# A change to a kernel

A Trainium2 kernel in raw Bass. Each change is traced through the code before it is run; then its result is given, and at the end why.

## The inputs

From the reference program:

~~~python
D_MODEL = 1024
BATCH = 1
SEQ = 256
DEPTH = 2
HEAD_DIM = 64
MIX_WIDTH = D_MODEL
MOBA_HEADS = 6
MLSTM_HEADS = 4
SWA_Q_HEADS = 6
SWA_KV_HEADS = 2
MOBA_WIDTH = MOBA_HEADS * HEAD_DIM
MLSTM_WIDTH = MLSTM_HEADS * HEAD_DIM
SWA_Q_WIDTH = SWA_Q_HEADS * HEAD_DIM
SWA_KV_WIDTH = SWA_KV_HEADS * HEAD_DIM
MOBA_BLOCK = 256
MOBA_TOPK = 3
MOBA_Q_CHUNK = 64
MLSTM_CHUNK = 64
CONV_WIDTH = 4
SWA_WINDOW = 128
ROPE_THETA = 10000.0
D_FF = 4 * D_MODEL
NORM_EPS = 1e-6
IN_SPLITS = (MOBA_WIDTH, MOBA_WIDTH, MOBA_WIDTH, SWA_Q_WIDTH, SWA_KV_WIDTH, SWA_KV_WIDTH, 2 * MLSTM_WIDTH, MLSTM_WIDTH, MLSTM_WIDTH, MLSTM_HEADS, MLSTM_HEADS)
IN_WIDTH = sum(IN_SPLITS)
RET_HEADS = D_MODEL // 128
RET_QK_DIM = 64
RET_V_DIM = 128
RET_QK = RET_HEADS * RET_QK_DIM
RET_V = RET_HEADS * RET_V_DIM
CHUNK = 128
ROPE_BASE = 10000.0
POOL_WINDOWS = (2, 4, 8, 16)
POOL_GROUPS = len(POOL_WINDOWS)
POOL_DIM = D_MODEL // 2
POOL_GROUP_DIM = POOL_DIM // POOL_GROUPS
N_BRANCH = 2
N_MOD = 6
def setup_inputs(seed=0):
    out = dict(first_inputs(seed))
    for name, value in second_inputs(seed + 1).items():
        if name != "x":
            out[name + "_2"] = value
    return out
def setup_inputs(seed=0):
    import zlib
    import numpy as np
    out = dict(_drawn_inputs(seed))
    spreads = {}
    factors = {'conv_b': 4.173,
     'igate_b': 35.783,
     'mlstm_norm': 4.624,
     'moba_q_norm': 8.0,
     'moba_k_norm': 8.0,
     'swa_q_norm': 8.0,
     'swa_k_norm': 8.0,
     'swa_sinks': 3.728,
     'b_ada_2': 8.0,
     'norm1_2': 8.0,
     'pool_scale_2': 6.306,
     'norm2_2': 8.0,
     'final_norm_2': 8.151}
    for name, (base, spread) in spreads.items():
        noise = np.random.default_rng([zlib.crc32(name.encode()), seed]).standard_normal(out[name].shape)
        drawn = base * np.exp(spread * noise) if base else spread * noise
        out[name] = __import__('jax').numpy.asarray(drawn.astype(out[name].dtype))
    for name, factor in factors.items():
        out[name] = (out[name] * factor).astype(out[name].dtype)
    return out
~~~

## The kernel

This version passes the check below. Parts that the changes do not touch are left out, as marked.

~~~python
from contextlib import ExitStack
import concourse.bass as bass
from concourse import mybir
F32 = mybir.dt.float32
F32R = mybir.dt.float32r
ACT = mybir.ActivationFunctionType
ALU = mybir.AluOpType
AX = mybir.AxisListType.X
ds = bass.ds
P = 128
D = 1024
S = 256
KT = D // P
LAYERS = 2
# ... lines 15 to 34 left out
MOD = 6 * KT
# ... lines 36 to 39 left out
FFN = [(kind, u) for u in range(22) for kind in "GP"]
def ffo_runs(d):
    runs, f = [], 8 * d
    while f < 8 * d + 8:
        n, k = divmod(f, 22)
        count = min(22 - k, 8 * d + 8 - f)
        runs.append((f - 8 * d, n, k, count))
        f += count
    return runs
FFO_END = [(22 * (n + 1) + 7) // 8 - 1 for n in range(KT)]
FFO_WHOLE = [22 * (n + 1) % 8 == 0 for n in range(KT)]
ADA_UNITS = 4
ADA_PLAN = {
    ("A", 0): (0, 7, lambda q: 4 + q * 28 // 24 if q < 24 else 32 + (q - 24) * 25 // 32),
    ("A", 1): (7, 7, lambda q: 4 + q * 28 // 24 if q < 24 else 32 + (q - 24) * 25 // 32),
    ("P", 0): (14, 2, None),
    ("F", 0): (16, 4, lambda q: 5 + q * 52 // 32),
    ("P", 1): (20, 2, None),
    ("F", 1): (22, 2, lambda q: 6 + 2 * q),
}
P_LOADS = (3, 4, 5, 12, 13, 16, 18, 22)
def ada_loads(stage):
    g0, n, at = ADA_PLAN[stage]
    if stage[0] == "P":
        return [(p, g0 * ADA_UNITS + i) for i, p in enumerate(P_LOADS)]
    return [(NS + i if i < 3 else at(2 * i - 5) + 1 + NS, g0 * ADA_UNITS + i) for i in range(n * ADA_UNITS)]
def ada_tiles(stage):
    g0, n, at = ADA_PLAN[stage]
    beside = {}
    for q in range(8 * n):
        beside.setdefault(at(q), []).append(8 * g0 + q)
    return beside
# ... lines 72 to 82 stand in the diff
V_LN1, V_LN2, V_N1, V_N2, V_FIN, V_C, V_CONVB, V_PSC, V_CONVW = 0, 16, 32, 48, 64, 72, 80, 88, 96
V_BADA, V_MLN, V_HN = 128, 224, 228
VECS = 236
K_ID, K_ONE, K_BLK, K_COS, K_SIN = 0, 128, 256, 384, 640
K_MT, K_SEL, K_PAIR = 896, 1152, 1664
K_DEC, K_CNT = 896, 2944
NCON = 3008
N_MASK, N_DEC, NCONST = 1920, 2688, 4800
def shape_constants():
    import numpy as np
    f = np.float32
    c = np.zeros((P, NCONST), f)
    p = np.arange(P)
    t = np.arange(S)
    c[:, K_ID:K_ID + P] = np.eye(P, dtype=f)
    c[:, K_ONE:K_ONE + P] = 1.0
    c[:, K_BLK:K_BLK + P] = (p[:, None] // HD == p[None, :] // HD)
    inv = f(10000.0) ** (-np.arange(0, HD, 2, dtype=f) / f(HD))
    ang = t.astype(f)[None, :] * inv[p % (HD // 2)][:, None]
    c[:, K_COS:K_COS + S] = np.cos(ang)
    c[:, K_SIN:K_SIN + S] = np.sin(ang) * np.where(p % HD < HD // 2, f(-1.0), f(1.0))[:, None]
    q1 = p[:, None] + P
    c[:, N_MASK:N_MASK + P] = np.where(p[None, :] <= p[:, None], 0.0, -BIG)
    c[:, N_MASK + P:N_MASK + 3 * P] = np.where(t[None, :] <= q1, 0.0, -BIG)
    c[:, N_MASK + 384:N_MASK + 384 + P] = c[:, N_MASK:N_MASK + P]
    c[:, N_MASK + 384 + P:N_MASK + 384 + 3 * P] = np.where((t[None, :] <= q1) & (q1 - t[None, :] < P), 0.0, -BIG)
    c[:, K_MT:K_MT + S] = np.where(t[None, :] >= p[:, None], 0.0, BIG)
    for h in range(4):
        c[h, K_SEL + h * P:K_SEL + (h + 1) * P] = 1.0
        c[h, K_PAIR + h * HD:K_PAIR + (h + 1) * HD] = 1.0
    for h in range(8):
        g = np.log1p(-(f(2.0) ** (f(-5.0) - f(h))))
# ... lines 115 to 130 left out
def program(nc, consts, x, ln1, w_in, conv_w, conv_b, igate_b, fgate_b, mlstm_norm, moba_q_norm, moba_k_norm,
# ... lines 132 to 135 left out
    with ctx:
        def sb(name, shape, dt=F32, stack=ctx):
            return stack.enter_context(nc.sbuf_tensor(name, shape, dt))
        def sem(name):
            return ctx.enter_context(nc.semaphore(name))
        with ExitStack() as landing:
            raw = sb("raw", [P, NS, KT, P], F32, landing)
        w_lo = sb("w_lo", [P, NS, KT, P], F32R)
        w_hi = sb("w_hi", [P, NS, KT, P], F32R)
        con = sb("con", [P, NCON])
        with ExitStack() as mask_landing:
            mask_raw = sb("mask_raw", [P, 768], F32, mask_landing)
        masks = sb("masks", [P, 768], F32R)
        ident_r = sb("ident_r", [P, P], F32R)
        xT = sb("xT", [P, KT, S])
        h2 = sb("h2", [P, KT, 2, W], F32R)
        with ExitStack() as beside_y:
            ada = sb("ada", [P, 3, 2, ADA_GROUP], F32, beside_y)
            ada_acc = sb("ada_acc", [P, 2, ADA_GROUP], F32, beside_y)
        y2 = sb("y2", [P, KT, 2, S], F32R)
        sqt = sb("sqt", [P, 2, 2, S])
        ssq = sb("ssq", [P, 2, S])
        rstd = sb("rstd", [P, W])
        var = sb("var", [P, S])
        rs_tmp = sb("rs_tmp", [P, S])
        rstd2 = sb("rstd2", [P, S])
        vecT = sb("vecT", [P, VECS])
        modT = sb("modT", [P, LAYERS * MOD])
        nx = sb("nx", [P, LAYERS, KT])
        nx2 = sb("nx2", [P, LAYERS, KT])
        gate_b = sb("gate_b", [4, 4])
        sinkrow = sb("sinkrow", [1, 12])
        sink = sb("sink", [P, 12])
        negsink = sb("negsink", [P, 12])
# ... lines 170 to 176 stand in the diff
        with ExitStack() as mlp:
            u2 = sb("u2", [P, MLP_UP, 2, S], F32R, mlp)
            ru = sb("ru", [P, 2, 2 * S], F32, mlp)
        with ExitStack() as ffn:
            sb("under_gt", [P, 22 * 2 * S], F32, ffn)
            gt = sb("gt", [P, 2, W], F32, ffn)
            upv = sb("upv", [P, 2, W], F32, ffn)
        with ExitStack() as ends:
            xtok = sb("xtok", [P, 2, D], F32, ends)
            rows = sb("rows", [P, 2, P], F32, ends)
        with ExitStack() as last:
            sb("under_hf", [P, 22 * 2 * S + 4 * W], F32, last)
            hf = sb("hf", [P, KT, S], F32, last)
        with ExitStack() as mix_a:
            proj = sb("proj", [P, 22, S], F32, mix_a)
            with ExitStack() as first_steps:
                gi = sb("gi", [4, S], F32, first_steps)
                gf = sb("gf", [4, S], F32, first_steps)
                g_a = sb("g_a", [4, S], F32, first_steps)
                g_F = sb("g_F", [4, S], F32, first_steps)
            rot = sb("rot", [P, 2, 512], F32, mix_a)
            g_u = sb("g_u", [4, S], F32, mix_a)
            g_M = sb("g_M", [4, S], F32, mix_a)
            g_G = sb("g_G", [4, S], F32, mix_a)
            g_E = sb("g_E", [4, S], F32, mix_a)
            ones4 = sb("ones4", [4, S], F32, mix_a)
            vtok = sb("vtok", [P, 3, 4, P], F32, mix_a)
            skswap = sb("skswap", [P, S], F32, mix_a)
            rv = sb("rv", [P, 2, 512], F32, mix_a)
            rr = sb("rr", [P, 2, 512], F32, mix_a)
            seed2 = sb("seed2", [P, 512], F32, mix_a)
            sqq = sb("sqq", [P, 512], F32, mix_a)
# ... lines 209 to 244 left out
        vec = lambda at: vecT[:, at:at + 1]
# ... lines 246 to 249 left out
        mod_of = lambda l, at, n=1: modT[:, l * MOD + at:l * MOD + at + n]
        acc = ctx.enter_context(nc.psum_tensor("acc", [P, 4, 512], F32))
        mx = ctx.enter_context(nc.psum_tensor("mx", [P, 4, 512], F32))
# ... lines 253 to 263 left out
        ada_sum = sem("ada_sum"); ada_row = sem("ada_row"); ada_col = sem("ada_col"); ada_out = sem("ada_out")
# ... lines 265 to 321 left out
        def _(sp):
# ... lines 323 to 348 left out
            for l in range(LAYERS):
                i = a0[l]
                e0 = l * A_PROJ
                pending = ada_loads(("A", l))
# ... lines 353 to 393 left out
            for l in range(LAYERS):
# ... lines 395 to 421 left out
                pending = ada_loads(("F", l))
# ... lines 423 to 425 left out
                for d in range(22):
                    i = b_ffn[l] + FFN_IN + d
                    for n, (at, chunk, k, count) in enumerate(ffo_runs(d)):
                        src = ffo_v[:, l * 22 + k:l * 22 + k + count, chunk * P:(chunk + 1) * P]
                        if n == 0:
                            load(i, raw[:, i % NS, 0:count], src)
                        else:
                            sp.dma_start(raw[:, i % NS, at:at + count], src).then_inc(landed[i % NS], 16)
# ... lines 434 to 458 left out
        def _(act):
# ... lines 460 to 506 left out
            for l in range(LAYERS):
# ... lines 508 to 531 left out
                def conv_silu():
                    act.wait_ge(cv_ready, l + 1)
                    if l == 0:
                        nc.scalar.activation(cact[:], vecT[:, V_C:V_C + KT], ACT.Silu).then_inc(c_silu, 1)
# ... lines 536 to 738 left out
            for l in range(LAYERS):
# ... lines 740 to 765 left out
                def gated_high(q):
                    act.wait_ge(b_gt, l * 4 + q + 1)
                    if q == 0:
                        act.wait_ge(ada_out, (16, 22)[l])
# ... lines 770 to 897 left out
        def _(dve):
# ... lines 899 to 906 left out
            def refine(c, r, x, t):
                c.link(V.tensor_tensor(t, r, r, ALU.mult))
                c.link(V.scalar_tensor_tensor(t, t, -0.5, x, ALU.mult, ALU.mult))
                c.link(V.scalar_tensor_tensor(r, t, 1.5, r, ALU.add, ALU.mult))
# ... lines 911 to 924 left out
            def square_tile(v, k):
                dve.wait_ge(n_sq, N_SQ[v] + k + 1)
                if k >= 2:
                    if k >= 4:
                        dve.wait_ge(n_acc, N_ACC[v] + k - 3)
                    V.tensor_tensor(ssq[:, k % 2], ssq[:, k % 2], sqt[:, k % 2, 0], ALU.add).then_inc(n_acc, 1)
# ... lines 931 to 940 left out
            def norm_squares(v, b):
                dve.wait_ge(n_sq, N_SQ[v] + b + 1)
                if b:
                    if b > 1:
                        dve.wait_ge(n_acc, N_ACC[v] + b - 1)
                    V.tensor_tensor(ssq[:], ssq[:], sqt[:, b % 2], ALU.add).then_inc(n_acc, 1)
            def norm_var(v, width=S):
                dve.wait_ge(n_ss, v + 1)
                V.tensor_scalar(var[:, 0:width], mx[:, 0, 0:width], D * EPS, None, ALU.add).then_inc(n_var, 1)
            def norm_root(v, width=S):
                dve.wait_ge(n_rs, v + 1)
                refine(cn, rstd[:, 0:width], var[:, 0:width], rs_tmp[:, 0:width])
            def norm_rstd(v, width=S):
                norm_var(v, width)
                norm_root(v, width)
            ca = Chain(dve, chain_ada, 0)
            def ada_product(q):
                e, part = divmod(q, 2)
                g, k = divmod(q, 8)
                o = ada_acc[:, 0]
                if q == 0:
                    dve.wait_ge(c_silu, 1)
                if part == 0:
                    dve.wait_ge(ada_landed[e % 3], 16 * (e // 3) + 16)
                w = cact[:, k:k + 1]
                if k == 0:
                    if g >= 1:
                        dve.wait_ge(ada_row, g)
                    ins = V.tensor_scalar(o, ada[:, e % 3, 0], w, None, ALU.mult)
                else:
                    if part == 0:
                        dve.wait_ge(ada_sum, e)
                    else:
                        ca.wait(ca.n)
                    ins = V.scalar_tensor_tensor(o, ada[:, e % 3, part], w, o, ALU.mult, ALU.add)
                if part:
# ... lines 977 to 1001 stand in the diff
                                       ALU.add, ALU.mult).then_inc(nx_ready, 1)
            boot = Chain(dve, chain_boot, 0)
            boot.done(V.memset(head_eps[:], HD * EPS))
            boot.done(V.memset(mean_eps[:], EPS))
            boot.done(V.memset(rstd[:, S:], 1.0))
            def tokens_turned(b):
                dve.wait_ge(boot_t, b + 1 + (b >= 2))
                V.tensor_copy(xT[:, 2 * b:2 * b + 2].rearrange("p k t -> p (k t)"), mx[:, b]).then_inc(x_ready, 2 if b < 3 else 4)
                dve.wait_ge(x_ready, (2, 0, 4, 8)[b])
            def rest_of_vectors():
                dve.wait_ge(boot_t, 6)
                boot.done(V.tensor_reduce(ada_fold[:], ident.rearrange("p (a k) -> p k a", a=4), AX, ALU.add))
                boot.done(V.tensor_scalar(vecT[:, V_LN2:V_C], acc[:, 3, V_LN2:V_C], float(D) ** 0.5, None, ALU.mult))
                V.tensor_copy(vecT[:, V_C:P], acc[:, 3, V_C:P]).then_inc(vec_ready, 1)
                boot.done(V.tensor_copy(vecT[:, P:V_MLN], acc[:, 3, P:V_MLN]))
                boot.done(V.tensor_scalar(vecT[:, V_MLN:VECS], acc[:, 3, V_MLN:VECS], float(HD) ** 0.5, None, ALU.mult))
                boot.link(V.tensor_copy(sink[:], acc[:, 3, 256:268]))
                boot.link(V.tensor_scalar(negsink[:], sink[:], -1.0, None, ALU.mult))
                dve.wait_ge(s_small, 48)
            tokens_turned(0)
            dve.wait_ge(boot_t, 3)
            V.tensor_scalar(vecT[:, 0:V_LN2], acc[:, 3, 256:256 + V_LN2], float(D) ** 0.5, None, ALU.mult).then_inc(vec_ready, 1)
            dve.wait_ge(vec_ready, 1)
            tokens_turned(2)
            tokens_turned(3)
            low_tile(0, 0, ln1_of(0))
            low_tile(0, 1, ln1_of(0))
            lo_upto(0)
            dve.wait_ge(x_second, 1)
            for k in range(2, KT):
                low_tile(0, k, ln1_of(0))
# ... lines 1033 to 1035 left out
            for l in range(LAYERS):
# ... lines 1037 to 1045 left out
                def gates_biased():
                    c.wait(c.n)
                    c.done(V.tensor_scalar(gi[:], gi[:], gate_b[:, l:l + 1], None, ALU.add))
                    c.link(V.tensor_scalar(gf[:], gf[:], gate_b[:, 2 + l:3 + l], None, ALU.add))
                    V.scalar_tensor_tensor(g_a[:], gf[:], -1.0, gf[:], ALU.mult, ALU.min).then_inc(f_abs, 1)
                    dve.wait_ge(f_abs, l + 1)
                def gate_maxima():
                    dve.wait_ge(f_ln, l + 1)
                    c.link(V.scalar_tensor_tensor(gf[:], gf[:], 0.0, g_a[:], ALU.min, ALU.subtract))
                    c.link(V.tensor_tensor_scan(g_F[:], ones4[:], gf[:], 0.0, ALU.mult, ALU.add))
# ... lines 1056 to 1058 left out
                    V.tensor_tensor(g_G[:], g_F[:], g_M[:], ALU.add).then_inc(f_G, 1)
# ... lines 1060 to 1071 left out
                def convolve(j):
                    for k in range(4):
# ... lines 1074 to 1078 left out
                        ins = V.scalar_tensor_tensor(cv[:, k, j:], src[:, 0:S - j], vec(V_CONVW + l * 16 + (3 - j) * 4 + k), cv[:, k, j:],
                                                     ALU.mult, ALU.add)
# ... lines 1081 to 1088 left out
                def head_norm(g):
# ... lines 1090 to 1092 left out
                    c.link(V.scalar_tensor_tensor(r, seed2[:], 1.5, r, ALU.add, ALU.mult))
# ... lines 1094 to 1098 left out
                def rope(g):
# ... lines 1100 to 1105 left out
                    V.tensor_tensor(pair, pair, r3, ALU.add).then_inc(qk_rope, 1)
                    dve.wait_ge(qk_rope, l * 5 + g + 1)
                def arguments(h):
# ... lines 1109 to 1114 left out
                    V.scalar_tensor_tensor(marg[:, i, 0:S], mbc[:, h], nucol[:, h:h + 1], con[:, K_MT:K_MT + S],
                                           ALU.add, ALU.add)
                    V.scalar_tensor_tensor(marg[:, i, S:384], mbc[:, h, P:S], nucol[:, 4 + h:5 + h], con[:, K_MT:K_MT + P],
                                           ALU.add, ALU.add).then_inc(ml_arg, 1)
# ... lines 1119 to 1135 left out
                def ml_variance():
                    dve.wait_ge(ml_ss, l + 1)
                    V.scalar_tensor_tensor(m_v, m_d, HD * EPS, mx[:, 0], ALU.mult, ALU.add).then_inc(ml_v, 1)
# ... lines 1139 to 1165 left out
                def probabilities(j):
                    i = j % 2
                    dve.wait_ge(at_e, l * 6 + j + 1)
                    if PAIRS[j] >= 3:
                        c.link(V.tensor_tensor(st_den[:, i], st_den[:, i], st_es[:, i], ALU.add))
# ... lines 1171 to 1182 left out
                def residual(b):
# ... lines 1184 to 1188 left out
                    V.tensor_tensor(pair, acc[:, b].rearrange("p (c t) -> p c t", c=2), pair, ALU.add).then_inc(x_ready, 2)
# ... lines 1190 to 1315 left out
                ada_beside = beside(("A", l))
                for j in range(MLP_UP // 2):
# ... lines 1318 to 1323 left out
                    V.tensor_tensor(ru[:, j % 2].rearrange("p (c t) -> p c t", c=2), acc[:, b:b + 2, 0:S], sqt[:, 0],
                                    ALU.add).then_inc(u_pos, 1)
# ... lines 1326 to 1337 left out
                for d in range(32):
# ... lines 1339 to 1345 left out
                    if s == 3:
# ... lines 1347 to 1351 left out
                        c.link(V.tensor_tensor(t, mx[:, 1 + n % 3, 0:S], sqt[:, n % 2, 1], ALU.add))
                        c.link(V.tensor_tensor(t, t, rstd2[:], ALU.mult))
                        V.tensor_tensor(xT[:, n], t, xT[:, n], ALU.add).then_inc(x_ready, 1)
# ... lines 1355 to 1359 left out
            for l in range(LAYERS):
# ... lines 1361 to 1367 left out
                def rope2(g):
# ... lines 1369 to 1374 left out
                    V.tensor_tensor(pair, pair, r3, ALU.add).then_inc(b_rope, 1)
# ... lines 1376 to 1385 left out
                def gated(q):
# ... lines 1387 to 1390 left out
                    c.link(V.scalar_tensor_tensor(rb[:], b_tmp[:], 1.5, rb[:], ALU.add, ALU.mult))
# ... lines 1392 to 1399 left out
                def pooled(g):
# ... lines 1401 to 1403 left out
                    for n in range(g + 1):
                        a, b = n % 2, 1 - n % 2
                        step = 1 << n
                        c.link(V.tensor_tensor(pad[:, b, 16:], pad[:, a, 16:], pad[:, a, 16 - step:16 + S - step], ALU.add))
# ... lines 1408 to 1426 left out
                def pool_merged(j):
# ... lines 1428 to 1433 left out
                    V.tensor_tensor(ap2, ap2, ar2, ALU.add).then_inc(b_ap, 1)
# ... lines 1435 to 1441 left out
                def norm_gain2():
                    dve.wait_ge(ada_out, (16, 22)[l])
                    V.scalar_tensor_tensor(nx2[:, l], mod_of(l, 4 * KT, KT), 1.0, vecT[:, V_N2 + l * KT:V_N2 + (l + 1) * KT],
                                           ALU.add, ALU.mult).then_inc(nx_ready, 1)
                    dve.wait_ge(nx_ready, (2, 4)[l])
                def residual2(j):
                    dve.wait_ge(slab_used, b_out0[l] + j + 1)
                    V.scalar_tensor_tensor(xT[:, j], acc[:, j % 4, 0:S], mod_of(l, 2 * KT + j), xT[:, j],
                                           ALU.mult, ALU.add).then_inc(x_ready, 1)
                    dve.wait_ge(x_ready, 8 * v + j + 1)
                g0 = ADA_PLAN["P", l][0]
                lo_upto(p0 + 2)
                c.done(V.memset(pad[:], 0.0))
                lo_upto(p0 + 5)
                norm_var(l * 2 + 4)
                lo_upto(p0 + 6)
                norm_root(l * 2 + 4)
                ada_product(8 * g0 + 0)
                to_sbuf(0, 1, 2)
                ada_product(8 * g0 + 1)
                ada_product(8 * g0 + 2)
                lo_upto(p0 + 8)
                ada_product(8 * g0 + 3)
                lo_upto(p0 + 9)
                to_sbuf(3, 4)
                lo_upto(p0 + 10)
                ada_product(8 * g0 + 4)
                to_sbuf(5, 6)
                rope2(0)
                lo_upto(p0 + 11)
                to_sbuf(7)
                ada_product(8 * g0 + 5)
                ada_product(8 * g0 + 6)
# ... lines 1475 to 1481 stand in the diff
                rope2(2)
                to_sbuf(11, 12)
                ada_product(8 * g0 + 8)
                to_sbuf(13)
                ada_product(8 * g0 + 9)
                lo_upto(p0 + 18)
                to_sbuf(14)
                ada_product(8 * g0 + 10)
                lo_upto(p0 + 20)
                rope2(3)
                to_sbuf(15, 16)
                lo_upto(p0 + 21)
                ada_product(8 * g0 + 11)
                to_sbuf(17)
                decayed(0)
                lo_upto(p0 + 22)
                ada_product(8 * g0 + 12)
                lo_upto(p0 + 24)
                to_sbuf(18, 19)
                lo_upto(p0 + 27)
                to_sbuf(20)
                ada_product(8 * g0 + 13)
# ... lines 1504 to 1514 stand in the diff
                decayed(2)
                decayed(3)
                lo_upto(p0 + 31)
                to_sbuf(26)
                pooled(0)
                to_sbuf(27)
                pooled(1)
                lo_upto(p0 + 32)
                to_sbuf(28)
                gated(0)
                lo_upto(p0 + 34)
                to_sbuf(29)
                gated_low(0)
                to_sbuf(30)
                pooled(2)
                lo_upto(p0 + 35)
                to_sbuf(31)
                gated(1)
                decayed(4)
                decayed(5)
                to_sbuf(32)
                lo_upto(p0 + 37)
                gated_low(1)
                to_sbuf(33)
                decayed(6)
                to_sbuf(34)
                decayed(7)
                lo_upto(p0 + 39)
                gated(2)
                to_sbuf(35)
                lo_upto(p0 + 41)
# ... lines 1546 to 1615 left out
                ada_beside = beside(("F", l))
                for u in range(22):
# ... lines 1618 to 1628 left out
                    V.scalar_tensor_tensor(up[:, 0:S], up[:, 0:S], up[:, S:S + 1], gate[:, 0:S], ALU.add, ALU.mult).then_inc(g_prod, 1)
# ... lines 1630 to 1636 left out
                if l == 0:
                    dve.wait_ge(ada_out, 16)
# ... lines 1639 to 1641 left out
                for d in range(22):
# ... lines 1643 to 1649 left out
                    if d == FFO_END[n]:
# ... lines 1651 to 1658 left out
                        c.link(V.scalar_tensor_tensor(xT[:, n], mx[:, 1 + n % 3, S:], gate, xT[:, n], ALU.mult, ALU.add))
                        V.scalar_tensor_tensor(xT[:, n], mx[:, 1 + n % 3, 0:S], gate, xT[:, n], ALU.mult, ALU.add).then_inc(x_ready, 1)
# ... lines 1661 to 1672 left out
        def _(pe):
            mm = nc.tensor.matmul
            def slab(i, rhs, outp, before=None):
                pe.wait_ge(lo_ready, i + 1)
                for k in range(KT):
                    if before:
                        before(k)
                    mm(outp, w_hi[:, i % NS, k], rhs[:, k, 0], start=k == 0, stop=False)
                    mm(outp, w_hi[:, i % NS, k], rhs[:, k, 1], start=False, stop=False)
                    ins = mm(outp, w_lo[:, i % NS, k], rhs[:, k, 0], start=False, stop=k == KT - 1)
                return ins
            def slab_pool(i, outp, n):
                cols = lambda w, k: w[:, i % NS].rearrange("p k n -> p (k n)")[:, k * 256 + n * P:k * 256 + (n + 1) * P]
                pe.wait_ge(lo_ready, i + 1)
                for k in range(4):
                    mm(outp, cols(w_hi, k), h_hi[:, k, 0:S], start=k == 0, stop=False)
                    mm(outp, cols(w_hi, k), h_lo[:, k, 0:S], start=False, stop=False)
                    ins = mm(outp, cols(w_lo, k), h_hi[:, k, 0:S], start=False, stop=k == 3)
                return ins
            def both(bank, i, j, part, first, last):
                mm(halves(bank), w_hi[:, i % NS, j], part, start=first, stop=False)
                return mm(bank[:, S:], w_lo[:, i % NS, j], part[:, 0], start=False, stop=last)
            def slab_both(i, rhs, bank, before=None, first=True, last=True):
                pe.wait_ge(lo_ready, i + 1)
                for k in range(KT):
                    if before:
                        before(k)
                    ins = both(bank, i, k, rhs(k), first and k == 0, last and k == KT - 1)
                return ins
            def row_chunk(i, n, hi, lo, first, last):
                o = acc[:, n // 2, n % 2 * S:(n % 2 + 1) * S]
                mm(o, w_hi[:, i % NS, n], hi, start=first and n % 2 == 0, stop=False)
                mm(o, w_hi[:, i % NS, n], lo, start=False, stop=False)
                return mm(o, w_lo[:, i % NS, n], hi, start=False, stop=last and n % 2 == 1)
            def norm_sum(v):
                pe.wait_ge(n_acc, N_ACC[v + 1])
                if ADA_DONE[v]:
# ... lines 1710 to 1720 stand in the diff
                for _ in range(n):
                    mm(acc[:, 2, S:], ident, con[:, 0:K_BLK], start=True, stop=True)
            pe.wait_ge(s_con, 16)
            keep_going(3)
            for b in range(4):
                if b % 2 == 0:
                    pe.wait_ge(s_x[b // 2], 16)
                for k in range(2):
                    for t in range(2):
                        kt = 2 * b + k
                        ins = nc.tensor.transpose(mx[:, b, (2 * k + t) * P:(2 * k + t + 1) * P],
                                                  xtok[:, t, kt * P:(kt + 1) * P], ident)
                ins.then_inc(boot_t, 1)
                if b == 1:
                    pe.wait_ge(s_ln1, 16)
                    nc.tensor.transpose(acc[:, 3, 256:256 + V_LN2], rows[0:V_LN2, 0], con[0:V_LN2, K_ID:K_ID + V_LN2]).then_inc(boot_t, 1)
            keep_going(4)
            def rest_of_vectors():
                pe.wait_ge(s_rows, 8 * 16)
                pe.wait_ge(vec_ready, 1)
                nc.tensor.transpose(acc[:, 3, 0:P], rows[:, 0], ident)
                pe.wait_ge(s_rows2, 10 * 16)
                nc.tensor.transpose(acc[:, 3, P:VECS], rows[0:VECS - P, 1], con[0:VECS - P, K_ID:K_ID + VECS - P])
                pe.wait_ge(s_small, 48)
                mm(acc[:, 3, 256:268], one[0:1, :], sinkrow[:], start=True, stop=True).then_inc(boot_t, 1)
            for l in range(LAYERS):
                p0, o0, m0 = a0[l], a_out[l], a_mlp[l]
                e0 = l * A_PROJ
                def project(*ix):
                    for i in ix:
                        if i >= 3:
# ... lines 1752 to 1755 left out
                def gate_rows(n):
                    pe.wait_ge(s_con, 32)
                    pe.wait_ge(f_M, l + 1)
                    for i in range(2):
                        h = 2 * n + i
                        ins = mm(mx[:, 1 + n, i * S:(i + 1) * S], con[0:4, K_SEL + h * P:K_SEL + (h + 1) * P], g_M[:],
                                 start=True, stop=True)
                    ins.then_inc(f_bc, 1)
                def gate_columns():
                    pe.wait_ge(s_con, 32)
                    pe.wait_ge(f_M, l + 1)
                    for t in range(2):
                        mm(mx[:, 3, 4 * t:4 * t + 4], g_u[:, t * P:(t + 1) * P], con[0:4, K_ID:K_ID + 4], start=True, stop=True)
                    pe.wait_ge(f_E2, l + 1)
                    for n in range(2):
                        ins = mm(mx[:, 0, n * S:(n + 1) * S], con[0:4, K_PAIR + n * P:K_PAIR + (n + 1) * P], g_E[:],
# ... lines 1772 to 1781 left out
                def sums(g):
# ... lines 1783 to 1785 left out
                    mm(acc[:, 3], blk, sqq[:], start=True, stop=True).then_inc(qk_ss, 1)
                def ml_scores(k):
                    if k == 0:
                        pe.wait_ge(cv_silu, l + 1)
                    for a, t, n in ((0, 0, S), (S, P, P)):
                        for i in range(2):
                            b = i * HD
                            ins = mm(mx[:, i, a:a + n], cv[b:b + HD, 2 + k, t:t + P], cv[b:b + HD, k, t:t + n], start=True, stop=True)
                    ins.then_inc(ml_s, 1)
                def ml_outputs(k):
# ... lines 1796 to 1798 left out
                    for bank in (2, 3):
                        for t, (a, n) in enumerate(((0, S), (S, P))):
                            for i in range(2):
                                b = i * HD
                                lhs = vtok[:, 0, 2 * k + t, b:b + HD] if bank == 2 else one[:, 0:HD]
                                ins = mm(mx[b:b + HD, bank, k * S + t * P:(k + 1) * S], lhs, m_w[k][:, i, a:a + n],
                                         start=t == 0, stop=t == 1)
                    ins.then_inc(ml_nd, 2)
                def at_scores(j):
# ... lines 1808 to 1814 left out
                    for i in range(2):
                        if p < 3:
                            mm(mx[:, i, 0:384].rearrange("p (b k) -> p b k", b=3)[:, 0:3:2], ident_r[:],
                               masks[:, 0:P].unsqueeze(1).to_broadcast([P, 2, P]), start=True, stop=False)
                        else:
                            mm(mx[:, i, 0:384], ident_r[:], masks[:, 384:768], start=True, stop=False)
                    for a, t, k0, k1 in ((0, 0, 0, P), (P, P, 0, P), (2 * P, P, P, S)) if p < 3 else ((0, 0, 0, P), (P, P, 0, S)):
                        for i in range(2):
# ... lines 1823 to 1828 left out
                            ins = mm(mx[:, i, a:a + k1 - k0], q[:, t:t + P], key[:, k0:k1], start=False, stop=k1 == S)
# ... lines 1830 to 1836 left out
                def at_outputs(j):
# ... lines 1838 to 1848 left out
                    for bank, t, a, first, last in ((2, 0, 0, True, True), (3, 0, P, True, False), (3, 1, 2 * P, False, True)):
                        for i in range(2):
                            ins = mm(mx[i * HD:(i + 1) * HD, bank, 384:512], v(i, t), pT[:, i, a:a + P], start=first, stop=last)
                    ins.then_inc(at_o, 1)
                def ml_sums():
                    pe.wait_ge(ml_sq, l + 1)
                    mm(mx[:, 0], blk, m_sq, start=True, stop=True).then_inc(ml_ss, 1)
# ... lines 1856 to 1965 left out
                pe.wait_ge(at_e, l * 6 + 5)
                at_scores(5)
                at_outputs(3)
                out_bank(4, 1)
                out_bank(4, 2)
                pe.wait_ge(at_y, l * 6 + 4)
                turn(4)
                out_bank(4, 0)
                out_bank(3, 3)
                out_bank(5, 2)
                at_outputs(4)
                out_bank(5, 0)
                out_bank(5, 1)
                pe.wait_ge(at_y, l * 6 + 5)
                turn(5)
                out_bank(6, 1)
                at_outputs(5)
                out_bank(6, 0)
                out_bank(6, 2)
                out_bank(7, 0)
                out_bank(7, 1)
                out_bank(4, 3)
                out_bank(7, 2)
                out_bank(5, 3)
                out_bank(6, 3)
                out_bank(7, 3)
                up_part(0, 0, 6)
                up_part(1, 0, 6)
                up_part(0, 6, 8)
                up_part(1, 6, 8)
                norm_sum(l * 2 + 1)
# ... lines 1997 to 2004 stand in the diff
                        up_slab(k)
                    ada_after(k)
                for d in range(32):
                    n, s = divmod(d, 4)
                    if n >= 3 and s == 0:
                        pe.wait_ge(x_ready, 8 * (l * 2 + 2) + n - 2)
                    slab_both(m0 + MLP_UP + d, lambda k: u2[:, 8 * s + k], mx[:, 1 + n % 3], first=s == 0, last=s == 3,
                              before=(lambda k: pe.wait_ge(u_ready, l * 16 + 4 * s + k // 2 + 1)) if n == 0 else None,
                              ).then_inc(slab_used, 1)
                    ada_after(MLP_UP + d)
            def to_tokens(k):
                pe.wait_ge(fin_h, k + 1)
                for t in range(2):
                    ins = nc.tensor.transpose(acc[:, 2 * t + k // 4, k % 4 * P:(k % 4 + 1) * P], hf[:, k, t * P:(t + 1) * P], ident)
                    if k == 7:
                        ins.then_inc(fin_t, 1)
            for l in range(LAYERS):
                p0, f0 = b0[l], b_ffn[l]
                e0 = l * B_PROJ
                def project(*chunks):
                    for i in chunks:
                        if i >= 4:
                            pe.wait_ge(bp_ev, e0 + i - 3)
                        slab(p0 + i, h2, acc[:, i % 4, 0:W],
                             before=(lambda k: pe.wait_ge(h_ready, l * 16 + 32 + k + 1)) if i == 0 else
                             (lambda k: norm_sum(l * 2 + 4) if k == 4 else None) if i == 1 else None).then_inc(slab_used, 1)
                def values2(g):
                    pe.wait_ge(bp_sh, e0 + B_V + 2 * g + 2)
                    for n in range(2):
                        for t in range(2):
                            ins = nc.tensor.transpose(mx[:, 2 + g % 2, (2 * n + t) * P:(2 * n + t + 1) * P],
                                                      projb[:, B_V + 2 * g + n, t * P:(t + 1) * P], ident)
                    ins.then_inc(b_vt, 1)
                def ret_scores(q):
# ... lines 2039 to 2041 left out
                    for a, t, n in ((0, 0, S), (S, P, P)):
                        for i in range(2):
                            b = i * HD
                            ins = mm(mx[:, i, a:a + n], projb[b:b + HD, B_K + q, t:t + P], projb[b:b + HD, B_Q + q, t:t + n],
# ... lines 2046 to 2048 left out
                def ret_outputs(q):
                    pe.wait_ge(b_vsb, l * 4 + q + 1)
                    for i in range(2):
                        h = 2 * q + i
                        pe.wait_ge(b_p, l * 8 + h + 1)
                        for t, (a, n) in enumerate(((0, S), (S, P))):
                            ins = mm(mx[:, 2, i * S + t * P:(i + 1) * S], vtokb[:, h // 2, 2 * (h % 2) + t], pb[:, i, a:a + n],
                                     start=t == 0, stop=t == 1)
                    ins.then_inc(b_ret, 1)
                def grouped(g):
                    pe.wait_ge(b_pool, l * 4 + g + 1)
                    mm(mx[:, g, 0:S], wgrp[:, l * 4 + g], projb[:, B_PIN + g, 0:S], start=True, stop=True).then_inc(b_grp, 1)
                def ret_sums(q):
                    pe.wait_ge(b_sq, l * 4 + q + 1)
                    mm(mx[:, 3], one, sqb[:], start=True, stop=True).then_inc(b_ss, 1)
# ... lines 2064 to 2077 left out
                def pool_slab(j):
                    if j == 0:
                        pe.wait_ge(b_z, l * 4 + 4)
                    bank_free(B_RET + j)
                    for n in range(2):
                        ins = slab_pool(b_pool0[l] + j, acc[:, j, n * S:(n + 1) * S], n)
                    ins.then_inc(slab_used, 1)
                def out_part(j, k0, k1):
                    i, o = b_out0[l] + j, acc[:, j, 0:S]
                    if k0 == 0:
                        bank_free(B_RET + B_POOL + j)
                        pe.wait_ge(lo_ready, i + 1)
                    for k in range(k0, k1):
                        if j == 0:
                            pe.wait_ge(b_mrg, l * 4 + k // 2 + 1)
                        mm(o, w_hi[:, i % NS, k], y_hi[:, k], start=k == 0, stop=False)
                        mm(o, w_hi[:, i % NS, k], y_lo[:, k], start=False, stop=False)
                        ins = mm(o, w_lo[:, i % NS, k], y_hi[:, k], start=False, stop=k == KT - 1)
                    if k1 == KT:
                        ins.then_inc(slab_used, 1)
                def out_slab(j):
                    bank_free(B_RET + B_POOL + j)
                    slab(b_out0[l] + j, y2, acc[:, j % 4, 0:S]).then_inc(slab_used, 1)
                g0 = ADA_PLAN["P", l][0]
                project(0, 1, 2, 3, 4, 5, 6, 7, 8, 9, 10, 11, 12, 13, 14, 15, 16)
                values2(0)
                project(17, 18)
                pe.wait_ge(n_var, l * 2 + 5)
                ret_scores(0)
                values2(1)
                project(19, 20, 21)
                pe.wait_ge(b_vsb, l * 4 + 1)
# ... lines 2110 to 2116 stand in the diff
                pe.wait_ge(ada_out, g0 + 2)
                ret_scores(1)
                project(26)
                pe.wait_ge(b_vsb, l * 4 + 2)
                ret_sums(0)
                ret_scores(2)
                project(27, 28, 29, 30)
                pe.wait_ge(b_gt, l * 4 + 1)
                ret_outputs(1)
                project(31)
                pe.wait_ge(b_r, l * 4 + 1)
                ret_sums(1)
                project(32, 33, 34)
                pe.wait_ge(b_r, l * 4 + 2)
                values2(3)
                ret_scores(3)
                pe.wait_ge(b_gt, l * 4 + 2)
                ret_outputs(2)
                project(35)
                pe.wait_ge(b_vsb, l * 4 + 4)
                ret_sums(2)
                project(36)
                pe.wait_ge(b_p, l * 8 + 7)
                grouped(0)
                project(37, 38)
                pe.wait_ge(b_p, l * 8 + 8)
                grouped(1)
                pe.wait_ge(b_gt, l * 4 + 3)
                ret_outputs(3)
                project(39)
                pe.wait_ge(b_r, l * 4 + 3)
                ret_sums(3)
                project(40, 41, 42, 43)
                pe.wait_ge(b_gt, l * 4 + 4)
                grouped(2)
                pe.wait_ge(b_r, l * 4 + 4)
                grouped(3)
                ret_slab(0)
                ret_slab(1)
                ret_slab(2)
                ret_slab(3)
                ret_slab(4)
                ret_slab(5)
                ret_slab(6)
                ret_slab(7)
                pool_slab(0)
                pool_slab(1)
                pool_slab(2)
                pool_slab(3)
                out_part(0, 0, 6)
                out_part(1, 0, 6)
                out_part(0, 6, 8)
                out_part(1, 6, 8)
                out_slab(2)
                out_slab(3)
                out_slab(4)
                out_slab(5)
# ... lines 2174 to 2181 stand in the diff
                    else:
                        pe.wait_ge(x_ready, 8 * (l * 2 + 5) + s + 5)
                    slab(f0 + s, h2, acc[:, s % 4, 0:W],
                         before=(lambda t: pe.wait_ge(h_ready, l * 16 + 40 + t + 1)) if s == 0 else
                         (lambda t: norm_sum(l * 2 + 5) if t == 4 else None) if s == 1 else None).then_inc(slab_used, 1)
                    if s == 3:
                        pe.wait_ge(n_var, l * 2 + 6)
                    ada_after(s)
                ends = 0
                for d in range(22):
                    i = f0 + FFN_IN + d
                    pe.wait_ge(lo_ready, i + 1)
                    for at, n, k0, count in ffo_runs(d):
                        if n >= 3 and k0 == 0:
                            pe.wait_ge(x_ready, 8 * (l * 2 + 6) + n - 2)
                        for k in range(k0, k0 + count):
                            if n == 0:
                                pe.wait_ge(g_ready, l * 22 + k + 1)
                            ins = both(mx[:, 1 + n % 3], i, at + k - k0, u2[:, k], k == 0, k == 21)
                        if k == 21 and not FFO_WHOLE[n]:
                            ins.then_inc(chunk_done, 1)
                    ins.then_inc(slab_used, 1)
                    ada_after(FFN_IN + d)
                    if l == 1 and d >= 2 and d - 2 in FFO_END:
                        to_tokens(FFO_END.index(d - 2))
            to_tokens(7)
            pe.wait_ge(n_acc, N_ACC[9])
            for t in range(2):
                for n in range(2):
                    ins = mm(mx[:, 0, t:t + 1], ssq[:, n, t * P:(t + 1) * P], one[:, 0:1], start=n == 0, stop=n == 1)
            ins.then_inc(n_ss, 1)
_INS = ["x", "ln1", "w_in", "conv_w", "conv_b", "igate_b", "fgate_b", "mlstm_norm", "moba_q_norm", "moba_k_norm",
# ... lines 2214 to 2229 left out
~~~

## The check

Each version is built for the chip and then run in the instruction-level simulator with its race detector on. The run must end, and the outputs must be finite and agree with the reference within bounds. A version can fail by a data race, a semaphore race, a deadlock, NaN or inf, wrong values, a read of memory that it has not written, or a refusal by the build. The simulator fills memory that was never written with NaN and refuses most reads of bytes that still belong to an earlier tile.

## Change 1, to the kernel above

~~~diff
--- before.py
+++ after.py
@@ -72,11 +72,9 @@
 def ada_sums_at(stage, later):
     g0, n, at = ADA_PLAN[stage]
     return {at(8 * i + 7) + later: g0 + i for i in range(n)}
-ADA_STAGES = (("A", 0), ("A", 1), ("P", 0), ("F", 0), ("P", 1), ("F", 1))
-def ada_end(stage, later):
-    g0, n, at = ADA_PLAN[stage]
-    return at(8 * n - 1) + later
-ADA_DONE = (0, 0, 7, 7, 14, 16, 20, 22, 24)
+ADA_FOLDS = ((0, 7), (7, 9), (16, 6), (22, 2))
+FOLD_A, FOLD_F = 8, 39
+ADA_DONE = (0, 0, 0, 0, 7, 16, 16, 22, 24)
 TILE_NORMS = (2, 4, 5, 6, 7, 8)
 N_SQ = [sum(8 if v in TILE_NORMS else 4 for v in range(n)) for n in range(10)]
 N_ACC = [sum(6 if v in TILE_NORMS else 3 for v in range(n)) for n in range(10)]
@@ -170,7 +168,7 @@
         cact = sb("cact", [P, KT])
         head_eps = sb("head_eps", [P, 1])
         ada_fold = sb("ada_fold", [P, 32])
-        ada_rows = sb("ada_rows", [P, 7, 4, 4])
+        ada_rows = sb("ada_rows", [P, 9, 4, 4])
         few = sb("few", [P, 16])
         mean_eps = sb("mean_eps", [P, 1])
         wgrp = sb("wgrp", [P, LAYERS * 4, P])
@@ -977,25 +975,30 @@
                     ins.then_inc(ada_sum, 1)
                 else:
                     ca.done(ins)
-            def ada_turned(stage, g):
+            def ada_turned(g):
+                n = [at <= g < at + count for at, count in ADA_FOLDS].index(True)
                 dve.wait_ge(ada_sum, ADA_UNITS * (g + 1))
+                if n:
+                    dve.wait_ge(ada_col, n)
                 ca.link(V.transpose(ada_acc[:, 1], ada_acc[:, 0]))
-                V.tensor_reduce(ada_rows[:, g - ADA_PLAN[stage][0]].rearrange("p n m -> p (n m)"),
+                V.tensor_reduce(ada_rows[:, g - ADA_FOLDS[n][0]].rearrange("p n m -> p (n m)"),
                                 ada_acc[:, 1].rearrange("p (b k) -> p b k", b=16), AX, ALU.add).then_inc(ada_row, 1)
-            def ada_columns(stage):
-                g, n, at = ADA_PLAN[stage]
-                dve.wait_ge(ada_col, ADA_STAGES.index(stage) + 1)
-                V.tensor_tensor(modT[:, 4 * g:4 * (g + n)], mx[:, 0, 0:4 * n], vecT[:, V_BADA + 4 * g:V_BADA + 4 * (g + n)],
-                                ALU.add).then_inc(ada_out, n)
+            def ada_columns(n):
+                at, count = ADA_FOLDS[n]
+                dve.wait_ge(ada_col, n + 1)
+                V.tensor_tensor(modT[:, 4 * at:4 * (at + count)], mx[:, 0, 0:4 * count],
+                                vecT[:, V_BADA + 4 * at:V_BADA + 4 * (at + count)], ALU.add).then_inc(ada_out, count)
             def beside(stage):
                 tiles = ada_tiles(stage)
                 def work(p):
                     for q in tiles.get(p, ()):
                         ada_product(q)
                         if q % 8 == 7:
-                            ada_turned(stage, q // 8)
-                    if p == ada_end(stage, 6):
-                        ada_columns(stage)
+                            ada_turned(q // 8)
+                    if (*stage, p) == ("A", 1, FOLD_A + 2):
+                        ada_columns(0)
+                    if (*stage, p) == ("F", 1, FOLD_F + 2):
+                        ada_columns(3)
                 return work
             def norm_gain(l):
                 V.scalar_tensor_tensor(nx[:, l], mod_of(l, KT, KT), 1.0, vecT[:, V_N1 + l * KT:V_N1 + (l + 1) * KT],
@@ -1475,7 +1478,7 @@
                 lo_upto(p0 + 14)
                 ada_product(8 * g0 + 7)
                 to_sbuf(8, 9)
-                ada_turned(("P", l), g0)
+                ada_turned(g0)
                 lo_upto(p0 + 15)
                 to_sbuf(10)
                 rope2(1)
@@ -1504,11 +1507,11 @@
                 to_sbuf(21)
                 ada_product(8 * g0 + 14)
                 ada_product(8 * g0 + 15)
+                ada_turned(g0 + 1)
                 to_sbuf(22)
-                ada_turned(("P", l), g0 + 1)
                 decayed(1)
                 to_sbuf(23)
-                ada_columns(("P", l))
+                ada_columns(1 + l)
                 to_sbuf(24)
                 lo_upto(p0 + 29)
                 to_sbuf(25)
@@ -1710,11 +1713,11 @@
                     pe.wait_ge(ada_out, ADA_DONE[v])
                 mm(mx[:, 0, 0:S], one, ssq[:, 0], start=True, stop=False)
                 mm(mx[:, 0, 0:S], one, ssq[:, 1], start=False, stop=True).then_inc(n_ss, 1)
-            def ada_sums(stage):
-                g, n, at = ADA_PLAN[stage]
-                pe.wait_ge(ada_row, g + n)
+            def ada_sums(n):
+                at, count = ADA_FOLDS[n]
+                pe.wait_ge(ada_row, at + count)
                 for m in range(4):
-                    ins = mm(mx[32 * m:32 * (m + 1), 0, 0:4 * n], ada_fold[:], ada_rows[:, 0:n, :, m], start=True, stop=True)
+                    ins = mm(mx[32 * m:32 * (m + 1), 0, 0:4 * count], ada_fold[:], ada_rows[:, 0:count, :, m], start=True, stop=True)
                 ins.then_inc(ada_col, 1)
             h_part = lambda k: h2[:, k, :, 0:S]
             def keep_going(n):
@@ -1997,8 +2000,8 @@
                 up_slab(2)
                 up_slab(3)
                 def ada_after(p):
-                    if p == ada_end(("A", l), 4):
-                        ada_sums(("A", l))
+                    if (l, p) == (1, FOLD_A):
+                        ada_sums(0)
                 pe.wait_ge(n_var, l * 2 + 2)
                 for k in range(MLP_UP):
                     if k >= 4:
@@ -2110,7 +2113,7 @@
                 values2(2)
                 project(22, 23, 24)
                 pe.wait_ge(b_p, l * 8 + 1)
-                ada_sums(("P", l))
+                ada_sums(1 + l)
                 project(25)
                 pe.wait_ge(b_vsb, l * 4 + 3)
                 ret_outputs(0)
@@ -2174,8 +2177,8 @@
                 out_slab(6)
                 out_slab(7)
                 def ada_after(p):
-                    if p == ada_end(("F", l), 4):
-                        ada_sums(("F", l))
+                    if (l, p) == (1, FOLD_F):
+                        ada_sums(3)
                 for s in range(FFN_IN):
                     if s >= 4:
                         pe.wait_ge(g_up if s % 2 else g_scaled, l * 22 + s // 2 - 1)
~~~

### Trace

1. Hunks in order.
 - Constants: `ADA_STAGES` and `ada_end` go; `ADA_FOLDS = ((0, 7), (7, 9), (16, 6), (22, 2))`, `FOLD_A, FOLD_F = 8, 39` come; `ADA_DONE` is renumbered.
 - `ada_rows` goes from 7 to 9 groups, SBUF.
 - `ada_turned`, `ada_columns`, `beside` on VectorE: index by fold; new wait on `ada_col`; semaphores `ada_row`, `ada_out`; bank mx 0, `modT`.
 - P stage on VectorE: `ada_turned(g0 + 1)` moves before `to_sbuf(22)`; `ada_columns(1 + l)`.
 - `ada_sums(n)` on TensorE: mx 0, up to 36 columns.
 - A loop and F loop on TensorE: new call positions; P stage on TensorE: `ada_sums(1 + l)` in the old place.

2. Coverage of groups. The plan gives A0 0–6, A1 7–13, P0 14–15, F0 16–19, P1 20–21, F1 22–23. The folds are 0–6, 7–15, 16–21 and 22–23. Each fold closes after its last group: fold 0 in A1, fold 1 in P0, fold 2 in P1, fold 3 in F1. `ada_out` becomes 7, 16, 22, 24. `modT` columns are 0:28, 28:64, 64:88, 88:96, with bias `vecT` 128 to 224. All 96 columns are written once, in bounds.

3. `ada_rows` slots. Group 7 writes slot 0, 13 slot 6, 14 slot 7, 15 slot 8; group 16 slot 0, 21 slot 5; 22 and 23 slots 0 and 1. Nine slots suffice, and `ada_rows[:, 0:count, :, m]` reads only slots written in its fold. Can slot 0 be overwritten while TensorE still reads? Group 7 waits `ada_col` 1, which the last matmul of `ada_sums(0)` increments; TensorE matmuls complete in program order, as the Trainium skill's TensorE page states. Groups 16 and 22 wait 2 and 3. The reuse is ordered.

4. Can the new `ada_col` wait in `ada_turned(7)` deadlock? In A1, at(7) = 4 + 196//24 = 12, so it sits at p = 12, and `ada_columns(0)` waits for the same value at p = 10. TensorE issues `ada_sums(0)` after slab 8. Its wait, `ada_row` 7, is met by group 6 at A0's p = 32 + 24 = 56. Slab 8 needs VectorE work only from earlier pairs. The gap of two positions equals the former 4 against 6. Group 16 turns in F0 at 5 + 11 = 16, after P0 closed fold 1; group 22 turns after P1 closed fold 2. No cycle appears.

5. F1. Tiles sit at 6 + 2q: q = 7 at 20, q = 15 at 36. TensorE at s = 39 waits `ada_row` 24, produced at VectorE p = 36, which needs slabs no later than 37. VectorE at 41 waits `ada_col` 4, from TensorE after slab 39; that slab waits on products through index 39//2 − 1 = 18, so on work before VectorE's u = 20. Both positions are below 44, before the output loop whose first end is d = 2. No circular wait.

6. P stage. TensorE issues project up to 24, waits `b_p`, then `ada_sums(1)` waits `ada_row` 16. VectorE reaches `ada_turned(15)` after product 15, now before `to_sbuf(22)`. project(24) needs `bp_ev` e0 + 21, so chunks 0–20, and `to_sbuf(20)` stands earlier. VectorE then does `to_sbuf(22)`, `decayed(1)`, `to_sbuf(23)`, whose slabs are already issued, and waits `ada_col` 2. TensorE next waits `ada_out` g0 + 2: 16 after 7 + 9, and for l = 1, 22 after 16 + 6. Equality holds both times. For `ada_turned(15)`, `ada_sum` 64 comes from product 15 just above, and the `ca.link` orders transpose before reduction.

7. Bank mx 0 at the new place, A1 p = 8. Its previous content is the norm sum v = 3; `pe.wait_ge(n_var, l * 2 + 2)` demands 4 before the loop, so VectorE has read it. The up slabs go to acc and the down loop to mx 1–3. Next writer is `norm_sum(4)`, waiting `ADA_DONE[4]` = 7, so the column read is over. v = 5 waits 16, v = 6 waits 16 with no fold in F0, and v = 7 waits 22. The last sum in mx 0 waits the final `n_acc`, which follows VectorE's `ada_columns(3)` in its queue. The banks are protected.

8. Dropped waits: v = 2 and v = 3 no longer wait `ada_out` 7, and VectorE no longer waits `ada_col` at the end of A0 and of F0. `ada_acc` shares bytes with `y2` (`beside_y` closes before `y2`). Could `y2` be written in A1 while group 6's reduction still reads `ada_acc`? After p = 56 VectorE executes the last residual updates and the sums of squares for v = 2, whose `n_acc` TensorE awaits in `norm_sum(2)`, before any A1 write of `y2`. Is an increment of a later VectorE instruction enough? The Trainium skill gives VectorE a strict FIFO queue. The kernel itself leans on this: in `arguments`, the first `marg` write has no increment and only the second does `then_inc(ml_arg, 1)`, which serves both halves. The order survives by this path.

9. Consumers of `modT`. norm_gain(0) needs groups 2–3, ready at 7 in A1; norm_gain(1) needs 14–15, ready at 16 in P0. `gated_high` and `norm_gain2` wait (16, 22), both reached. In F0 the gate `ada_out` 16 covers groups 10–11. `residual2` in layer 1 needs groups 16–17, part of fold 2, closed in P1. Any wait for 14 or 20 would now stall until the P fold, perhaps for ever; the calls of `norm_gain` stand in omitted lines, so this stays open. The printed thresholds all fit.

10. Operands and space. `ada_rows` grows by 2·16·4 = 128 bytes per partition; the total cannot be formed. The moving operand has 36 columns, within one bank; the output starts at 0, 32, 64, 96. VectorE reads one PSUM input. fp32 throughout, all legal.

11. Weighing. No certain fault follows from the printed lines. Residual risk is an unseen `ada_out` threshold tied to the old steps 14 or 20. The riskiest new access is group 7's write over `ada_rows` slot 0, closed by `dve.wait_ge(ada_col, n)`. The forecast is a pass.

Verdict before the run: it passes the check (chance of passing: 79 in 100).

### Result

The version passed the check. It also gave the right result on a Trainium2 chip.

## Why change 1 passed

A near version deadlocked:

~~~text
DeadlockException: Deadlock detected!
simulate(): machine quiescent with 36 timeline(s) still parked — deadlock:
  core 0 I-1210: parked on SemWait { wait: SyncWait { sync_type: semaphore, id: 111, ant_name: Some("slab_used"), wait_mode: sem_ge_imm, wait_value: Some(421), wait_reg: None }, receive_overhead_ns: 0 }
  core 0 I-18413: parked on SemWait { wait: SyncWait { sync_type: semaphore, id: 122, ant_name: Some("ada_row"), wait_mode: sem_ge_imm, wait_value: Some(24), wait_reg: None }, receive_overhead_ns: 29 }
[cut]
~~~

From that version to this one:

~~~diff
--- before.py
+++ after.py
@@ -74,5 +74,5 @@
     return {at(8 * i + 7) + later: g0 + i for i in range(n)}
 ADA_FOLDS = ((0, 7), (7, 9), (16, 6), (22, 2))
-FOLD_A, FOLD_F = 8, 35
+FOLD_A, FOLD_F = 8, 39
 ADA_DONE = (0, 0, 0, 0, 7, 16, 16, 22, 24)
 TILE_NORMS = (2, 4, 5, 6, 7, 8)
~~~

The easiest place to break was the last fold, where TensorE stops on `pe.wait_ge(ada_row, at + count)` and so holds back every later slab. For fold 3 that wait needs 22 + 2 = 24, which comes from `ada_turned` of group 23. Its last product is q = 15, placed by `("F", 1): (22, 2, lambda q: 6 + 2 * q)` at position 36.

`FOLD_F = 39` puts `ada_sums(3)` after slab 39. By then TensorE has issued the slabs that VectorE needs to reach position 36. Slab 39 itself waits for `g_up` at 22 + 18 = 40. If each unit increments it once (that line is left out), this means units 0 to 17, before position 36.

The near version has 35. TensorE then stops before slab 36 and waits for a product placed at 36. Its message shows I-18413 parked on `ada_row` at 24, and I-1210 parked on `slab_used` at 421. The message names no engines, but of the printed waits only `ada_sums(3)` asks `ada_row` for 24, so I-18413 is TensorE; I-1210 waits for a slab that TensorE has not finished. The rule, that a fold must be issued late enough for its last product's slabs to be out, comes from the code and is confirmed by the message.

The trace in hindsight. The forecast was right. Step 5 decided it: it placed the last product at 36 and TensorE's wait after slab 39, the margin that the near version lacks.

Step 5 is false in one detail: "products through index 39//2 − 1 = 18". For odd s the line waits for `g_up`, not products, at 22 + 18 = 40, a count of 18 in layer 1, so the last index is 17 if each unit increments once. The conclusion stands.

Step 4 rested on left-out lines for what slab 8 needs, as step 5 did for VectorE's slab waits. Step 9 left open a threshold tied to 14 or 20; the pass shows that none blocks the run. Step 8's ordering drew no race report, and the chip run gave the right result.

To carry over. When a change moves a blocking TensorE wait among slabs, compare its position with that of the last VectorE product it awaits, and check that every slab needed to reach that product is issued before the wait.
